# A change to a kernel

A Trainium2 kernel in Tile. Each change is traced through the code before it is run; then its result is given, and at the end why.

## The inputs

From the reference program:

~~~python
D_MODEL = 1024
BATCH = 1
SEQ = 512
DEPTH = 1
NSA_HEADS = 8
NSA_KV_GROUPS = 2
NSA_HEADS_PER_GROUP = NSA_HEADS // NSA_KV_GROUPS
NSA_HEAD_DIM = 64
CMP_BLOCK = 32
CMP_STRIDE = 16
CMP_RATIO = CMP_BLOCK // CMP_STRIDE
CMP_HIDDEN = 256
SLC_BLOCK = 64
SLC_TOPK = 16
WINDOW = 512
Q_BLOCK = 128
GLA_HEADS = 4
GLA_KEY_DIM = 64
GLA_VAL_DIM = 128
GLA_RANK = 16
GLA_TAU = 16.0
GLA_CHUNK = 64
MOE_GROUPS = 4
MOE_EXPERTS_PER_GROUP = 8
MOE_N_EXPERTS = MOE_GROUPS * MOE_EXPERTS_PER_GROUP
MOE_TOPK = 2
MOE_D_FF = 512
ROPE_THETA = 10000.0
EPS = 1e-6
NEG_INF = -1e30
FORCED_SCORE = 1e4
NSA_Q_W = NSA_HEADS * NSA_HEAD_DIM
NSA_KV_W = NSA_KV_GROUPS * NSA_HEAD_DIM
GLA_QK_W = GLA_HEADS * GLA_KEY_DIM
GLA_V_W = GLA_HEADS * GLA_VAL_DIM
IN_SPLITS = (NSA_Q_W,) + (NSA_KV_W,) * 6 + (3 * NSA_HEADS, GLA_QK_W, GLA_QK_W, GLA_V_W, GLA_RANK, GLA_V_W, D_MODEL, D_MODEL)
IN_WIDTH = sum(IN_SPLITS)
kernel_name = "hybrid_nsa_gla_hmoe_block"
~~~

The reference program's inputs, by name, type and shape:

~~~text
x: float32 [1, 512, 1024]
positions: int32 [1, 512]
g_mix: float32 [1, 1024]
w_in: float32 [1, 1024, 4904]
cmp_pos_k: float32 [1, 32, 64]
cmp_w1_k: float32 [1, 2048, 256]
cmp_b1_k: float32 [1, 256]
cmp_w2_k: float32 [1, 256, 64]
cmp_b2_k: float32 [1, 64]
cmp_pos_v: float32 [1, 32, 64]
cmp_w1_v: float32 [1, 2048, 256]
cmp_b1_v: float32 [1, 256]
cmp_w2_v: float32 [1, 256, 64]
cmp_b2_v: float32 [1, 64]
gla_w_a2: float32 [1, 16, 256]
gla_b_a: float32 [1, 256]
gla_norm_g: float32 [1, 512]
w_proj_nsa: float32 [1, 512, 1024]
w_proj_gla: float32 [1, 512, 1024]
w_out: float32 [1, 1024, 1024]
g_ffn: float32 [1, 1024]
w_grp: float32 [1, 1024, 4]
b_grp: float32 [1, 4]
w_exp: float32 [1, 1024, 32]
b_exp: float32 [1, 32]
w_gate: float32 [1, 32, 1024, 512]
w_up: float32 [1, 32, 1024, 512]
w_down: float32 [1, 32, 512, 1024]
g_final: float32 [1024]
~~~

## The kernel

This version passes the check below. Parts that the changes do not touch are left out, as marked.

~~~python
import itertools
import math
from contextlib import ExitStack
import numpy as np
import concourse.bass as bass
import concourse.bacc as bacc
import concourse.tile as tile
from concourse import mybir
from concourse.bass_utils import run_bass_kernel_spmd
F32 = mybir.dt.float32
F32R = mybir.dt.float32r
I32 = mybir.dt.int32
# ... lines 13 to 15 left out
OP = mybir.AluOpType
AX = mybir.AxisListType
PSUM = bass.MemoryType.PSUM
P = 128
T = 512
NT = 4
D = 1024
KD = 8
NE = 32
FF = 512
CAP = 64
EPS = 1e-6
ROOT = D ** -0.5
# ... lines 29 to 39 left out
LEVELS = tuple(range(24, 193, 28))
NSA = (-1, -2, 10, -1, 5, -2, -3, -4, 3, -5, -6, 5, -3, 4, -4, 2, -5, 2, -6, 2, -7, -8, 14, -7, 1, -8, 1,
       -9, -10, 14, -9, 1, -10, 1, -11, -12, 7, -11, 2, -12)
def _w_in_columns():
    r = np.arange
    q = np.concatenate([r(h * 64, h * 64 + 64) for hh in range(4) for h in (hh, hh + 4)])
    chunks = [r(512, 768), r(1304, 1560), r(1560, 1816),
              np.concatenate([r(896, 1024), r(1152, 1280), r(1280, 1304), r(2328, 2344)]),
              r(1816, 2072), r(2072, 2328), r(2344, 2600), r(2600, 2856),
              q[:256], q[256:], np.concatenate([r(768, 896), r(1024, 1152)])]
    chunks += [r(3880 + 256 * i, 4136 + 256 * i) for i in range(4)]
    chunks += [r(2856 + 256 * i, 3112 + 256 * i) for i in range(4)]
# ... lines 52 to 58 stand in the diff
    "M": [("lt", 128), ("wr", 288), ("br", 36), ("i8", 8), ("gffT", 8), ("two", 36)],
}
PK, NPK = {}, {}
for _g, _l in _PACKS.items():
    _o = 0
    for _n, _w in _l:
# ... lines 65 to 67 left out
PK_KEEP = PK["invf"][1]
def _levels():
    return [64, 32, 16, 8, 4, 2, 1]
def build(tc, A, dbg=None):
    nc = tc.nc
    dbg = dbg or {}
    top = ExitStack()
    mm = nc.tensor.matmul
    def pool(name, side, stack=None, **kw):
        return (stack or top).enter_context(tc.tile_pool(name=name, bufs=kw.pop("bufs", 1), side=side,
# ... lines 78 to 83 left out
    nc.sync.dma_start(keep, A["pkE"][:, :PK_KEEP])
    packs = {}
    def cst(n):
        g, o, w = PK[n]
        if g == "E":
            return keep[:, o:o + w] if o < PK_KEEP else packs[g][:, o - PK_KEEP:o - PK_KEEP + w]
        return packs[g][:, o:o + w]
    def load_pack(g, p, tag=None):
        o = PK_KEEP if g == "E" else 0
        packs[g] = p.tile([P, NPK[g] - o], F32, name=tag or "pk" + g)
        nc.sync.dma_start(packs[g], A["pk" + g][:, o:])
# ... lines 95 to 100 left out
    ident = cst("ident")
    E = mybir.EngineType
    Ust = ExitStack()
    upool = pool("upool", "left", Ust)
    Gst = ExitStack()
    gb = pool("decay", "left", Gst)
    r1 = pool("r1", "right")
    wst = pool("wst", "right")
    PSst = ExitStack()
    psz = pool("psz", None, PSst, bufs=2, space=PSUM)
    PS1 = ExitStack()
    psS = pool("psS", None, PS1, bufs=2, space=PSUM)
    psT = pool("psT", None, PS1, bufs=1, space=PSUM)
    psO = pool("psO", None, PS1, bufs=1, space=PSUM)
    uhi = upool.tile([P, KD, T], F32R, name="uhi")
    ulo = upool.tile([P, KD, T], F32R, name="ulo")
    def split(hi, lo, src, lo_engine=nc.vector, gain=None):
        if gain is None:
            nc.scalar.activation(hi, src, AF.Copy)
            lo_engine.tensor_tensor(lo, src, hi.bitcast(F32), op=OP.subtract)
        else:
            nc.scalar.activation(hi, src, AF.Copy, scale=gain)
            nc.vector.scalar_tensor_tensor(lo, src, gain, hi.bitcast(F32), op0=OP.mult, op1=OP.subtract)
    raws = [0]
    def wload(src, K, n, pieces=2, into=None, raws_in=None, gain=None):
        if into:
            hi, lo = (into[0].tile([P, K * n], F32R, name=nm) for nm in into[1:])
        else:
            hi, lo = (wst.tile([P, K * n], F32R, name=nm, bufs=2) for nm in ("whi", "wlo"))
        s = K * n // pieces
        for i in range(pieces):
            c = slice(i * s, (i + 1) * s)
            if raws_in:
                raw = raws_in.tile([P, s], F32, name=f"raw{i}")
            else:
                raw = wst.tile([P, s], F32, name=f"raw{raws[0] % 3}")
# ... lines 137 to 141 left out
    woff = np.cumsum([0] + [1024 * len(c) for c in CHUNKS]).tolist()
    def zload(c, **kw):
        n = len(CHUNKS[c])
        return wload(A["w_in"][woff[c]:woff[c + 1]].rearrange("(p m) -> p m", p=P), KD, n, **kw)
# ... lines 146 to 148 left out
    def z_tok_steps(w, evac, n=256, per=2, into=None):
        hi, lo = w
        for t0 in range(0, NT, per):
            ps = into[t0] if into and t0 in into else psz.tile([P, per, n], F32, name="z")
            for i in range(per):
                ts = slice((t0 + i) * P, (t0 + i + 1) * P)
                for k in range(KD):
                    mm(ps[:, i], uhi[:, k, ts], hi[:, k], start=k == 0, stop=False)
                    mm(ps[:, i], uhi[:, k, ts], lo[:, k], start=False, stop=False)
                    mm(ps[:, i], ulo[:, k, ts], hi[:, k], start=False, stop=k == KD - 1)
                    yield
            evac(t0, ps)
    def z_T_steps(w, half, evac):
        hi, lo = w
        cs = slice(half * P, half * P + P)
        ps = psz.tile([P, T], F32, name="z")
        for k in range(KD):
            mm(ps, hi[:, k, cs], uhi[:, k], start=k == 0, stop=False)
            mm(ps, lo[:, k, cs], uhi[:, k], start=False, stop=False)
            mm(ps, hi[:, k, cs], ulo[:, k], start=False, stop=k == KD - 1)
# ... lines 169 to 196 left out
    for k0, n in FIRST:
        ks = slice(k0, k0 + n)
# ... lines 199 to 219 left out
    for k in range(KD):
        for half in range(2):
            cs = slice(half * P, half * P + P)
# ... lines 223 to 225 left out
    with tc.high_priority(offset=HP):
# ... lines 227 to 246 left out
    tp = psT.tile([P, NT, P], F32, name="T")
    for tt in range(NT):
# ... lines 249 to 277 left out
    cs_ = ep.tile([P, 5, 32], F32, name="cs")
    nc.scalar.activation(sn, ang, AF.Sin)
    nc.scalar.activation(cs_, nn, AF.Sin)
    for tt in range(NT):
# ... lines 282 to 302 left out
    tp = psT.tile([P, NT, P], F32, name="T")
    for tt in range(NT):
# ... lines 305 to 310 left out
        ps = aps[:, hp]
# ... lines 312 to 333 left out
    for half in range(2):
        z_T(w_c1, half, evac_gq)
    X = []
    for kv, half, pe in ((0, 1, "posv"), (1, 0, "posk")):
# ... lines 338 to 352 left out
    with tc.high_priority(offset=HP):
# ... lines 354 to 362 left out
        tp = psT.tile([P, NT, P], F32, name="T")
# ... lines 364 to 371 left out
        vp = psT.tile([P, 64], F32, name="T")
# ... lines 373 to 394 left out
    for half in range(2):
# ... lines 396 to 404 left out
        def f(t0, ps):
            for i in range(2):
                nc.scalar.activation(gvv[:, t0 + i, c0:c0 + 256], ps[:, i], AF.Copy,
                                     scale=rstd[:, t0 + i:t0 + i + 1])
# ... lines 409 to 417 left out
    tp = psT.tile([P, NT, P], F32, name="T")
# ... lines 419 to 456 left out
        ps = psS.tile([P, 8, 2, 64], F32, name="S")
# ... lines 458 to 487 left out
            tp = psT.tile([P, NT, P], F32, name="T")
# ... lines 489 to 494 left out
        def f(t0, ps):
            for i in range(2):
                nc.scalar.activation(Gs[:, t0 + i, c0:c0 + 256], ps[:, i], AF.Copy)
        return f
    def silu_gr(t):
        ts = gp.tile([P, 512], F32, name="tr", bufs=1)
# ... lines 501 to 508 left out
        for half in range(2):
            yield from z_T_steps(w, half, evac)
    def projections():
        todo = [(c, lambda w, e=e: z_tok_steps(w, e)) for c, e in ((4, evac_gv(0)), (5, evac_gv(256)), (6, evac_gr(0)), (7, evac_gr(256)))]
# ... lines 513 to 563 left out
        def f(t, a):
            sp = rp["p"].tile([P, 2, 4, 64], F32R, name="sp", bufs=2)
            a4 = a.rearrange("p (h g) d -> p h g d", g=2)
            nc.scalar.activation(sp[:, :, 0::3], a4, AF.Copy)
            nc.vector.tensor_tensor(sp[:, :, 1:3], a4, sp[:, :, 0::3].bitcast(F32), op=OP.subtract)
            yield
            tp = psT.tile([P, NT, P], F32, name="T")
            s8 = sp.bitcast(F32).rearrange("p h s d -> p (h s d)")
            for j in range(4):
                nc.tensor.transpose(tp[:, j], s8[:, j * P:j * P + P], ident)
            nc.scalar.activation(dst()[:, :, t * P:(t + 1) * P], tp, AF.Copy)
        return f
    def finish_k(t, a):
        ts = slice(t * P, t * P + P)
# ... lines 578 to 582 left out
        tp = psT.tile([P, NT, P], F32, name="T")
# ... lines 584 to 586 left out
        tp = psT.tile([P, NT, P], F32, name="T")
# ... lines 588 to 597 left out
    def ahead_by(n, of=nsa):
# ... lines 599 to 634 left out
    def turned(c):
        tp = psT.tile([P, NT, P], F32, name="T")
        for h in range(4):
            nc.tensor.transpose(tp[:, h], gla[c, "o"][:, h], ident)
        o = oThi[:, :, c * P:c * P + P]
        nc.scalar.activation(o, tp, AF.Copy)
        nc.vector.tensor_tensor(oTlo[:, :, c * P:c * P + P], tp, o.bitcast(F32), op=OP.subtract)
# ... lines 642 to 686 left out
        nc.vector.scalar_tensor_tensor(d, d, 1.0, ps, op0=OP.add, op1=OP.mult)
# ... lines 688 to 694 left out
        nc.vector.scalar_tensor_tensor(d, d, 1.0, ps, op0=OP.add, op1=OP.mult)
# ... lines 696 to 730 left out
        tp = psT.tile([P, NT, P], F32, name="T")
# ... lines 732 to 745 left out
        for tt, br, hp, i, nh, grp in us:
# ... lines 747 to 771 left out
    def transposed(tt, i, nh, pr, grp):
# ... lines 773 to 775 left out
        tp = psT.tile([P, nh * kn, P], F32, name="T")
# ... lines 777 to 780 left out
        if i // nh % 2:
            nc.scalar.activation(dst, tp, AF.Copy)
# ... lines 783 to 791 left out
    def attended(tt):
# ... lines 793 to 796 left out
        nc.scalar.activation(v(oN["hi"]), po_of[tt], AF.Copy)
        nc.vector.tensor_tensor(v(oN["lo"]), po_of[tt], v(oN["hi"]).bitcast(F32), op=OP.subtract)
    ahead_by(16 - FILL0 - (sum(f for f in NSA if f > 0) - 64), gate3)
    fillers = [(lambda i=i: wload(A["w_pg"][i], 4, 512, pieces=4, gain=lambda k: cst("gng")[:, k:k + 1]), lambda w, i=i: proj_steps(w, oThi, oTlo, evac_yb, i))
# ... lines 801 to 803 left out
    def steps():
        yield from gate3
        for i, (_, run) in enumerate(fillers):
            if i + 1 < len(fillers):
                w.append(fillers[i + 1][0]())
            yield from run(w[i])
    todo, done = steps(), [0]
    def fill(upto):
        while done[0] < upto:
            next(todo, None)
            done[0] += 1
    units = []
    for tt in (3, 2, 1, 0):
# ... lines 817 to 821 left out
    first = [n for n, u in enumerate(units) if not n or units[n - 1][0] != u[0]]
# ... lines 823 to 840 left out
    for n, (tt, br, hp, i, nh, grp) in enumerate(units):
        with tc.high_priority(offset=HP):
# ... lines 843 to 845 left out
        with tc.high_priority(offset=HP):
            transposed(tt, i, nh, prs.pop(n), grp)
# ... lines 848 to 854 left out
        if i + nh == 4:
# ... lines 856 to 861 left out
            later.append(fin)
# ... lines 863 to 870 left out
    for i in range(2):
        for _ in proj_steps(wload(A["w_pn"][i], 4, 512), oN["hi"], oN["lo"], evac_ya, i):
# ... lines 873 to 880 left out
    h4 = hpool.tile([P, NT, D], F32, name="h")
    h = [h4[:, t] for t in range(NT)]
    nc.sync.dma_start(h4, A["x"].rearrange("(t p) d -> p t d", p=P))
    W8 = hpool.tile([P, NT, NE // 2, 8], F32R, name="W8")
    val = hpool.tile([P, NT, NE], F32, name="val")
    rstd2 = hpool.tile([P, NT], F32, name="rstd2")
    cint = hpool.tile([P, 1], I32, name="cint")
    wk = pool("work", "right")
    RAst = ExitStack()
    ringA = pool("ring", "right", RAst)
    tiles = [(hpool, f"b{i}", 1, 2) for i in (0, 1)]
    tiles += [(ringA, f"a{i}", 1, 2) for i in (3, 4, 5, 6, 7, 9, 10)] + [(wst, "wlo", 2, 2)] * 2
    EARLY = len(tiles)
    tiles += [(ringA, f"a{i}", 1, 2) for i in range(3)]
    for i in (2, 4):
        tiles += [(wst, "whi", 2, 2)] + [(r1, f"s{j}", 1, 2) for j in (i, (i + 1) % 5)]
# ... lines 897 to 902 stand in the diff
            for k in ks:
                for e in (2 * p, 2 * p + 1):
                    v = A[n][e].rearrange("(p k) f -> p k f", p=P)
                    c = v.shape[1] // 2
                    yield v[:, c * k:c * k + c]
        for p in range(NE // 2):
            yield from rows_of("w_gate", p, range(p > 0, 2))
            yield from rows_of("w_up", p, range(2))
            if p < NE // 2 - 1:
                yield from rows_of("w_gate", p + 1, range(1))
                yield from rows_of("w_down", p, range(2))
        for c0, n in TAIL:
            for e in (NE - 2, NE - 1):
                yield A["w_down"][e].rearrange("(p k) f -> p k f", p=P)[:, :, c0:c0 + n]
    todo = list(pieces())
# ... lines 918 to 923 stand in the diff
        for _ in range(count):
# ... lines 925 to 932 stand in the diff
    def weights():
        taken[0] += 1
        free[0] += 1
        return ready.pop(taken[0] - 1)
    def refill():
        fetch(free[0])
        free[0] = 0
    tokc = wk.tile([P, NT], F32, name="tokc")
    nc.gpsimd.iota(tokc, pattern=[[P, NT]], base=-T, channel_multiplier=1, allow_small_or_imprecise_dtypes=True)
    tokr = wk.tile([P, T], F32, name="tokr")
    nc.gpsimd.iota(tokr, pattern=[[1, T]], base=-T, channel_multiplier=0, allow_small_or_imprecise_dtypes=True)
    for i, f in ((3, 1.0), (7, 0.0)):
        nc.gpsimd.tensor_scalar(W8[:, :, :, i], tokc[:, :, None].to_broadcast([P, NT, NE // 2]), f, 1.0, op0=OP.mult, op1=OP.mult)
    dpool = pool("dram", None, bufs=1, space=bass.MemoryType.DRAM)
    hs = dpool.tile([T, D], F32, name="hs")
    ssq2 = wk.tile([P, NT, 5], F32, name="ssq2")
# ... lines 949 to 953 left out
    vhi = wk.tile([P, 8, P], F32R, name="xb")
    wrs = vhi[:, 4:].rearrange("p a b -> p (a b)")[:, :432].rearrange("p (k n) -> p k n", k=6)
    vhi = vhi[:, :4].rearrange("p (j t) c -> p j t c", j=2)
    vlo = wk.tile([P, 2, 2, P], F32R, name="hdT")
    vT2 = None
    def w_out_done(q, t, ps):
        cq = slice(q * 256, q * 256 + 256)
        d = h[t][:, cq]
        with tc.high_priority(offset=HP):
# ... lines 963 to 966 left out
        with tc.high_priority(offset=HP):
            tp = psT.tile([P, 2, P], F32, name="T")
            for j in range(2):
                nc.tensor.transpose(tp[:, j], d[:, j * P:j * P + P], ident)
            if q < 3:
                hi, lo = (v[:, :, t // 2] for v in (vhi, vlo))
                nc.scalar.activation(hi, tp, AF.Copy)
                nc.vector.tensor_tensor(lo, tp, hi.bitcast(F32), op=OP.subtract)
            else:
                vT = vT2[:, t // 2]
                if t < 2:
                    nc.scalar.activation(vT, tp, AF.Copy)
# ... lines 979 to 987 left out
        for j in range(2):
# ... lines 989 to 994 left out
            else:
                mm(lgs[t], vT[:, j], wr8[:, k], start=False, stop=k == KD - 1, skip_group_check=True)
    loads = ExitStack()
    loads.enter_context(tc.manual_schedule(engines={E.SP}))
    raw_out = []
    for q in range(4):
        w3 = A["w_out"][q].rearrange("p (k n) -> p k n", k=KD)
        if q == 0:
            raw_out.append([wst.tile([P, 4, 256], F32, name=f"raw{i}") for i in (0, 2)])
            for kh in range(2):
                nc.sync.dma_start(raw_out[0][kh], w3[:, 4 * kh:4 * kh + 4])
        else:
            raw = ringA.tile([P, KD, 256], F32, name=f"a{q - 1}")
            nc.sync.dma_start(raw, w3)
            raw_out.append([raw[:, :4], raw[:, 4:]])
    load_pack("M", wst, tag="raw1")
# ... lines 1011 to 1013 left out
    wr8 = cst("wr").rearrange("p (k n) -> p k n", k=KD)
    nc.vector.tensor_tensor(wr8, wr8, cst("gffT")[:, :, None].to_broadcast([P, KD, 36]), op=OP.mult)
    for k, o in enumerate((0, 36)):
        w = wrs[:, :, o:o + 36]
        if k == 0:
# ... lines 1019 to 1029 stand in the diff
    row = lambda i: sm[:, i]
    wide = lambda a, n: a[:, :, None].to_broadcast([P, NT, n])
    tt, red = nc.vector.tensor_tensor, nc.vector.tensor_reduce
    finishing = []
    def advance():
        for g in (finishing[::-1] if q == 3 and kh else list(finishing)):
            if next(g, g) is g:
                finishing.remove(g)
    for q in range(4):
        with tc.manual_schedule(engines={E.PE} if q < 3 else {E.PE, E.Pool}) if True else ExitStack():
            ps2 = [psz.tile([P, 2, 256], F32, name="z") for _ in range(2)]
            for kh in range(2):
                w = wst.tile([P, 2, 4, 256], F32R, name="whi", bufs=2)
# ... lines 1043 to 1045 left out
                for t in (0, 2, 1, 3):
                    ts = slice(t * P, t * P + P)
                    ps = ps2[t // 2][:, t % 2]
                    for k in range(4):
                        mhi, mlo = (m[:, k, ts] for m in Mt[kh])
                        mm(ps, mhi, w[:, 0, k], start=t % 2 == 0 and kh == 0 and k == 0, stop=False, skip_group_check=True)
                        mm(ps, mhi, w[:, 1, k], start=False, stop=False, skip_group_check=True)
# ... lines 1053 to 1059 stand in the diff
                        for tt_ in range(NT):
                            c = tt_ % 2 * 256 + tt_ // 2 * P
                            mm(lgs[tt_], lgTs[:, c:c + P], cst("two")[:72], start=tt_ in (0, 3), stop=False, skip_group_check=True)
                    if kh:
                        finishing.append(w_out_done(q, t, ps))
                        next(finishing[-1])
            while finishing and q == 3:
                advance()
            if q == 3:
                with tc.high_priority(offset=HP):
                    for c in (slice(0, 3), slice(3, 4)):
                        red(row(0)[:, c], ssq2[:, c], axis=AX.X, op=OP.add)
                        nc.gpsimd.tensor_tensor(rstd2[:, c], row(0)[:, c], nhalf[:, c], op=OP.pow)
    ps = psS.tile([P, T], F32, name="S")
# ... lines 1074 to 1077 left out
    tmpr = wk.tile([P, 8, P], F32R, name="xb")
    ltr, onr = tmpr[:, 0], tmpr[:, 1]
    nc.gpsimd.tensor_copy(ltr, cst("lt"))
    nc.gpsimd.tensor_copy(onr, one.to_broadcast([P, P]))
    L = temp(NT, 36)
    for t in range(NT):
        nc.vector.scalar_tensor_tensor(L[:, t], lgs[t], rstd2[:, t:t + 1], cst("br"), op0=OP.mult, op1=OP.add)
    Lg = L[:, :, :4]
    iota = cst("i8")
    def first_max(x, n, m, s1, s2):
        red(m, x, axis=AX.X, op=OP.max)
        tt(s1, x, wide(m, n), op=OP.is_equal)
        nc.vector.scalar_tensor_tensor(s1, s1, -100.0, iota[:, None, :n].to_broadcast([P, NT, n]),
                                       op0=OP.mult, op1=OP.add)
        red(row(1), s1, axis=AX.X, op=OP.min)
        tt(s2, s1, wide(row(1), n), op=OP.is_equal)
# ... lines 1094 to 1098 left out
    gsel = g4[:, 1][:, :, :, None].to_broadcast([P, NT, 4, 8])
# ... lines 1100 to 1108 left out
    tt(e8[:, 2:4], iota[:, None, None].to_broadcast([P, 2, NT, 8]),
       at8[:, :, :2].rearrange("p t c -> p c t")[:, :, :, None].to_broadcast([P, 2, NT, 8]), op=OP.is_equal)
    tt(e8[:, 4], e8[:, 2], e8[:, 3], op=OP.add)
    Sel = tmpr[:, 2].rearrange("p (t g e) -> p t g e", t=NT, g=4)
    over = lambda a: a[:, :, None, :].to_broadcast([P, NT, 4, 8])
# ... lines 1114 to 1116 left out
    rk = psz.tile([P, NT + 1, NE], F32, name="z")
    rkf = rk.rearrange("p t e -> p (t e)")
    mm(rkf[:, :NT * NE], ltr, Sf, start=True, stop=False, skip_group_check=True)
    for t in range(1, NT + 1):
        mm(rkf[:, t * NE:], onr, Sf[:, :(NT + 1 - t) * NE], start=False, stop=t == NT, skip_group_check=True)
# ... lines 1122 to 1125 left out
    tt(row(8), row(7), row(6), op=OP.mult)
# ... lines 1127 to 1134 left out
    for i in range(2):
        for c in range(2):
            nc.gpsimd.tensor_tensor(W8[:, :, :, 4 * i + c].rearrange("p t (g e) -> p t g e", g=4),
                                    parts8[:, i, :, c::2].bitcast(F32)[:, :, None, :].to_broadcast([P, NT, 4, 4]),
                                    g4[:, 1][:, :, :, None].to_broadcast([P, NT, 4, 4]), op=OP.mult)
        nc.gpsimd.tensor_copy(W8[:, :, :, 4 * i + 2], wide(r2[:, i].bitcast(F32), NE // 2))
    slot = cst("slot")
    rows = (slice(0, 64), slice(64, 128))
# ... lines 1143 to 1157 stand in the diff
    nc.vector.tensor_copy(cint, cmax)
    dump("val", val)
    PSst.close()
    PMst = ExitStack()
    pp = pool("psM", None, PMst, space=PSUM)
    while used[0] < SLOTS:
        fetch(1)
# ... lines 1165 to 1197 stand in the diff
        red(s4, tp.rearrange("p i c -> p c i"), axis=AX.X, op=OP.add)
        nc.vector.tensor_copy(cw[:, 1:2], s4[:, 2:3])
        for i in range(2):
            nc.vector.tensor_tensor(cw[rows[i], 0:1], s4[rows[i], i:i + 1], s4[rows[i], 2:3], op=OP.mult)
        idx = None
        if pair > 0:
            idx = wk.tile([P, 1], I32, name="idx", bufs=2)
            nc.vector.tensor_scalar(idx, s4[:, 3:4], float(T), None, op0=OP.add)
        slots[pair] = cw, idx
    def spread(pair):
        nc.vector.tensor_scalar(ohs.rearrange("p t s -> p (t s)"), tokr, slots[pair][0][:, 5:6], None, op0=OP.is_equal)
    def combine(yh, c0):
        cs = slice(c0, c0 + 512)
        for t in range(NT):
            ps = pp.tile([P, 512], F32, name="ccTT"[t], bufs=2)
            for i, y in enumerate(yh):
                mm(ps, ohs[:, t].bitcast(y.dtype), y, start=i == 0, stop=i == len(yh) - 1)
            tt(acc[t][:, cs], acc[t][:, cs], ps, op=OP.add)
    def scaled(y, cw, c0=0):
        hi, lo = (t[:, c0:c0 + y.shape[1]] for t in (yhi, ylo))
        nc.scalar.activation(hi, y, AF.Copy, scale=cw[:, 0:1])
        nc.vector.scalar_tensor_tensor(lo, y, cw[:, 0:1], hi.bitcast(F32), op0=OP.mult, op1=OP.subtract)
        return hi, lo
    oy = wst.tile([P, 2, 512], F32R, name="raw1")
# ... lines 1222 to 1228 stand in the diff
    loads.enter_context(tc.manual_schedule(engines={E.PE}))
    for pair in range(NE // 2):
        last = pair == NE // 2 - 1
        def rest_of(pcw, py, pyh, pair=pair, last=last):
            combine(pyh, 0)
            pyh = scaled(py[:, 512:], pcw)
            yield
            yield
            yield
            combine(pyh, 512)
# ... lines 1239 to 1245 stand in the diff
            if 0 in ks:
                ab[pair, tag] = pp.tile([P, FF], F32, name=tag)
            ps = ab[pair, tag]
            for k in ks:
                if k % 4 == 0:
# ... lines 1251 to 1275 stand in the diff
            cw = slots[pair][0]
            between = rest_of(*before)
            for tag, k in [("g", k) for k in range(4, KD, 2)] + [("u", k) for k in range(0, KD, 2)]:
                up_proj(tag, (k, k + 1))
                next(between, None)
        sl = wk.tile([P, FF], F32, name="pkM")
# ... lines 1282 to 1287 stand in the diff
                pass
            order.close()
        if not last:
            tp = pp.tile([P, 4, P], F32, name="T", bufs=2)
            for j in range(4):
                nc.tensor.transpose(tp[:, j], sl[:, j::4], ident)
            hdT = sl.rearrange("p (j s) -> p j s", j=4)
            nc.vector.tensor_copy(hdT[:, :2], tp[:, :2])
# ... lines 1296 to 1303 stand in the diff
                    w = [weights() for _ in range(2)]
                for half in range(2):
                    hs_ = slice(half * 512, half * 512 + 512)
                    for i in range(2):
                        mm(y[rows[i], hs_], hdT[:, j, rows[i]], w[i][:, j % 2, hs_], start=j == 0, stop=j == 3)
                if j % 2:
                    refill()
                if j == 1 and pair + 2 < NE // 2:
# ... lines 1312 to 1325 stand in the diff
                nc.tensor.transpose(tp, sl[:, j::4], ident)
                if j % 2:
                    nc.scalar.activation(hdT[:, j], tp, AF.Copy)
                else:
                    nc.vector.tensor_copy(hdT[:, j], tp)
            ss3 = wk.tile([P, NT, 3], F32, name="ss3")
            nc.vector.memset(ss3[:, :, 1:2], EPS)
            rs3 = wk.tile([P, 2, NT], F32, name="rs3")
            gh2 = [ringA.tile([P, 2, D], F32, name=n) for n in ("a3", "a4")]
            gh = [gh2[t // 2][:, t % 2] for t in range(NT)]
            def scale_of(t):
                ts = slice(t, t + 1)
                nc.gpsimd.tensor_tensor(rs3[:, 0, ts], rs3[:, 0, ts], ss3[:, t, 2:], op=OP.add)
                nc.gpsimd.tensor_tensor(rs3[:, 1, ts], rs3[:, 0, ts], nhalf[:, ts], op=OP.pow)
                return rs3[:, 1, ts]
            def down(i):
                c0, n = TAIL[i]
                yt = pp.tile([P, n], F32, name="guy"[i])
                w = [weights() for _ in range(2)]
                for j in range(4):
                    for r in range(2):
                        mm(yt[rows[r]], hdT[:, j, rows[r]], w[r][:, j], start=j == 0, stop=j == 3)
                o = slice(c0 % 512, c0 % 512 + n)
                def high():
                    nc.scalar.activation(yhi[:, o], yt, AF.Copy, scale=cw[:, 0:1])
                def low():
                    nc.vector.scalar_tensor_tensor(ylo[:, o], yt, cw[:, 0:1], yhi[:, o].bitcast(F32), op0=OP.mult, op1=OP.subtract)
                return high, low
            def spread_out(i, tags, per):
                c0, n = TAIL[i]
                o = slice(c0 % 512, c0 % 512 + n)
                out = []
                for t in range(NT):
                    if t % per == 0:
                        ps = pp.tile([P, per, n], F32, name=tags[t], **({} if tags[t] in "guy" else dict(bufs=2)))
                    for v, y in enumerate((yhi, ylo)):
                        mm(ps[:, t % per], ohs[:, t].bitcast(y.dtype), y[:, o], start=v == t % per == 0,
                           stop=v == 1 and t % per == per - 1, skip_group_check=True)
                    out.append(ps[:, t % per])
                return out
            def add_of(i, t, ps):
                cs = slice(TAIL[i][0], sum(TAIL[i]))
                tt(acc[t][:, cs], acc[t][:, cs], ps, op=OP.add)
            def square(t, half):
                jk = wk.tile([P, 512], F32, name="pkM")
                nc.scalar.activation(jk, acc[t][:, 512 * half:512 * half + 512], AF.Square, scale=ROOT,
                                     accum_out=ss3[:, t, 2 * half:2 * half + 1])
            def scaled_out(t, r):
                nc.scalar.activation(gh[t][:, :512], gh[t][:, :512], AF.Copy, scale=r)
                nc.vector.scalar_tensor_tensor(gh[t][:, 512:], acc[t][:, 512:], r, gfin[:, 512:], op0=OP.mult, op1=OP.mult)
                nc.sync.dma_start(A["out"][t * P:(t + 1) * P, :], gh[t])
            loads.enter_context(tc.manual_schedule(engines={E.Activation, E.DVE}))
            high, low = down(0)
            high(), low()
            high, low = down(1)
            p0 = spread_out(0, "ccTT", 1)
            high1, low1 = down(2)
            high()
            for t in range(NT):
                add_of(0, t, p0[t])
                nc.gpsimd.tensor_tensor(gh[t][:, :512], acc[t][:, :512], gfin[:, :512], op=OP.mult)
# ... lines 1387 to 1411 left out
    Ost = ExitStack()
    op_ = pool("over", "left", Ost)
    oq = pool("psV", None, Ost, bufs=2, space=PSUM)
    nmax = nc.values_load(cint[0:1, 0:1], min_val=0, max_val=T)
    with tc.If(nmax > CAP):
        wov = op_.tile([P, NT, NE], F32, name="wov")
        w16 = lambda t: t.rearrange("p t (c i) -> p t c i", i=2)
        wf = W8.bitcast(F32)
        wsum = op_.tile([P, NT, NE], F32, name="wsum")
        nc.vector.tensor_tensor(w16(wsum), wf[:, :, :, :2], wf[:, :, :, 4:6], op=OP.add)
        nc.vector.scalar_tensor_tensor(wov, val, CAP - 1000.0, wsum, op0=OP.is_ge, op1=OP.mult)
        vT4 = [wst.tile([P, 4, T], F32, name=n, bufs=2) for n in ("whi", "wlo")]
        vf = r1.tile([P, KD, P], F32, name="s2")
        for t in range(NT):
            hx = wst.tile([P, D], F32, name="raw0")
            nc.sync.dma_start(hx, hs[t * P:(t + 1) * P, :])
            nc.vector.tensor_scalar(vf, hx.rearrange("p (a k) -> p k a", k=KD), rstd2[:, t:t + 1], None, op0=OP.mult)
            for k0 in (0, 4):
                tp = oq.tile([P, NT, P], F32, name="a")
                for k in range(4):
                    nc.tensor.transpose(tp[:, k], vf[:, k0 + k], ident)
                nc.vector.tensor_tensor(vT4[k0 // 4][:, :, t * P:t * P + P], tp,
                                        cst("gff8")[:, k0:k0 + 4, None].to_broadcast([P, 4, P]), op=OP.mult)
        with tc.For_i(0, NE) as e:
            W = {}
            for n, k in (("w_gate", KD), ("w_up", KD), ("w_down", 4)):
                W[n] = op_.tile([P, k, 4096 // k], F32, name=n)
                nc.sync.dma_start(W[n], A[n][bass.ds(e, 1)].rearrange("o (p k) f -> p (o k) f", p=P))
# ... lines 1440 to 1442 left out
            for j in range(4):
                a = oq.tile([P, T], F32, name="a")
                b = oq.tile([P, T], F32, name="b")
                for k in range(KD):
                    mm(a, W["w_gate"][:, k, j::4], vT4[k // 4][:, k % 4], start=k == 0, stop=k == KD - 1)
                for k in range(KD):
                    mm(b, W["w_up"][:, k, j::4], vT4[k // 4][:, k % 4], start=k == 0, stop=k == KD - 1)
                nc.scalar.activation(hd4[:, j], a, AF.Silu)
                nc.vector.tensor_tensor(hd4[:, j], hd4[:, j], b, op=OP.mult)
            for t in range(NT):
                for half in range(2):
                    hs = slice(half * 512, half * 512 + 512)
                    a = oq.tile([P, T], F32, name="a")
                    for j in range(4):
                        mm(a, hd4[:, j, t * P:t * P + P], W["w_down"][:, j, hs], start=j == 0, stop=j == 3)
                    nc.vector.scalar_tensor_tensor(acc[t][:, hs], a, wc[:, t:t + 1], acc[t][:, hs], op0=OP.mult, op1=OP.add)
        gh2 = [r1.tile([P, 2, D], F32, name=n) for n in ("s3", "s4")]
        gh = [gh2[t // 2][:, t % 2] for t in range(NT)]
        for t in range(NT):
            nc.vector.tensor_tensor(gh[t], acc[t], gfin, op=OP.mult)
# ... lines 1463 to 1465 left out
            nc.sync.dma_start(A["out"][t * P:(t + 1) * P, :], gh[t])
    Ost.close()
    top.close()
def pack(inputs):
    f = lambda n: np.ascontiguousarray(np.asarray(inputs[n]))
    x = f("x")[0]
    d = {"x": x, "xT": np.ascontiguousarray(x.T.reshape(KD, P, T).transpose(1, 0, 2))}
    w_in = f("w_in")[0]
    d["w_in"] = np.concatenate([np.ascontiguousarray(
        w_in[:, c].reshape(KD, P, len(c)).transpose(1, 0, 2)).reshape(-1) for c in CHUNKS])
    pos = f("positions")[0]
    pi = np.zeros((P, 5), pos.dtype)
    pi[:, :4] = pos.reshape(NT, P).T
    for g in range(2):
        pi[64 + g * 31:64 + g * 31 + 31, 4] = pos[16 * np.arange(31) + 31]
    d["pos"] = pi
    wpn = f("w_proj_nsa")[0].reshape(2, 4, 64, D).transpose(0, 2, 1, 3).reshape(P, 4, D)
    halves = lambda w: np.ascontiguousarray(np.stack([w[:, :, :512], w[:, :, 512:]])).reshape(2, P, -1)
    d["w_pn"] = halves(wpn)
    d["w_pg"] = halves(f("w_proj_gla")[0].reshape(4, P, D).transpose(1, 0, 2))
    wo = f("w_out")[0].reshape(KD, P, 4, 256).transpose(2, 1, 0, 3)
    d["w_out"] = np.ascontiguousarray(wo).reshape(4, P, -1)
    for n in "kv":
        d["w1" + n] = np.ascontiguousarray(f("cmp_w1_" + n)[0].reshape(16, P, 256).transpose(1, 0, 2))
    pk = {g: np.zeros((P, n), np.float32) for g, n in NPK.items()}
    def put(n, a):
        g, o, w = PK[n]
        a = np.asarray(a)
        pk[g][:a.shape[0], o:o + w] = a.reshape(a.shape[0], w)
    put("gmix", f("g_mix")[0].reshape(KD, P).T)
    put("ba", f("gla_b_a")[0].reshape(2, P).T)
    for n in "kv":
        put("pos" + n, f("cmp_pos_" + n)[0].reshape(16, 2, 64).transpose(1, 2, 0).reshape(P, 16))
        put("b2" + n, np.repeat(f("cmp_b2_" + n), P, 0))
        put("w2" + n, f("cmp_w2_" + n)[0].reshape(2, P, 64).transpose(1, 0, 2))
    put("b1", np.repeat(np.stack([f("cmp_b1_v")[0], f("cmp_b1_k")[0]]), 64, 0))
    put("wa2", np.concatenate([f("gla_w_a2")[0]] * 3))
# ... lines 1503 to 1508 stand in the diff
    put("hmask", np.stack([i < 64, i >= 64], 1))
    half = np.arange(32, dtype=np.float32) / np.float32(32)
    inv = (np.float32(1) / np.float32(10000.0) ** half).astype(np.float32)
    put("invf", np.repeat(inv[None], P, 0))
    row = i % 62
    put("rowmask", np.stack([row < 31, row >= 31], 1))
    put("scan", np.repeat((np.arange(T) % P != 0)[None], P, 0))
    n62 = np.arange(62) % 31
    ok = (16 * n62[None, None] + 31) <= (np.arange(NT)[None, :, None] * P + i[:, None, None])
    put("cmpm", np.where(ok, 0.0, BIG).astype(np.float32))
    put("ok0", ok[:, 0])
    cm = np.zeros((P, T), np.float32)
    cm[:, 384:] = np.where(i[None] <= i[:, None], 0.0, BIG)
    put("cm", cm)
    put("gng", f("gla_norm_g")[0].reshape(4, P).T)
    put("lt", i[:, None] < i[None])
    put("slot", np.repeat(np.arange(64)[None] - 1000.0, P, 0))
    put("i8", np.repeat(np.arange(8)[None] * 1.0, P, 0))
    put("two", np.concatenate([np.eye(36)] * 2))
    for g, a in pk.items():
# ... lines 1529 to 1535 stand in the diff
    nc = bacc.Bacc("TRN2", target_bir_lowering=False, num_devices=1,
                   dynamic_dma_scratch_size=1024)
    A = {n[3:]: nc.dram_tensor(n, a.shape, mybir.dt.from_np(a.dtype), kind="ExternalInput").ap()
         for n, a in arrays.items()}
    A["out"] = nc.dram_tensor("out", (T, D), F32, kind="ExternalOutput").ap()
    with tile.TileContext(nc, schedule_with_timeline_sim=True) as tc:
        build(tc, A)
    r = run_bass_kernel_spmd(nc, [arrays], core_ids=[0])
    return r.results[0]["out"].reshape(1, T, D)
~~~

## The check

Each version is built for the chip and then run in the instruction-level simulator with its race detector on. The run must end, and the outputs must be finite and agree with the reference within bounds. A version can fail by a data race, a semaphore race, a deadlock, NaN or inf, wrong values, a read of memory that it has not written, or a refusal by the build. The simulator fills memory that was never written with NaN and refuses most reads of bytes that still belong to an earlier tile. Tile gives a tile its slot at its first write; tiles of one tag take their slots in the order in which the code first writes them, while other ready work may be reordered; a deadlock over slots is found when the kernel is built. The race detector takes semaphore waits and drains, with what follows from them, as order. Queue order serves between TensorE's matmuls and transposes, except in the row-tile case below; on another engine it does not order a compute instruction's write after an earlier compute instruction's read, whatever the distance. It also counts as data races, when nothing orders them, two engines on one PSUM bank and 32-partition quadrant, reads included; two matmuls from different row tiles of one tiling mode into one bank and quadrant; and two Pool instructions in which different Q7 cores both read or both write the same 16 partitions, the cores being counted from each operand's start partition. A wait on an engine's compute instruction covers its earlier compute instructions. Most reads of SBUF or PSUM bytes last written under another tensor's name are refused, padding included.

## Change 1, to the kernel above

~~~diff
--- before.py
+++ after.py
@@ -52,7 +52,7 @@
     return chunks
 CHUNKS = _w_in_columns()
 _PACKS = {
-    "E": [("gmix", 8), ("ident", 128), ("slot", 64), ("gff8", 8), ("none", 8), ("invf", 32), ("rowmask", 2), ("posv", 16), ("posk", 16),
+    "E": [("gmix", 8), ("ident", 128), ("slot", 64), ("gff8", 8), ("gfT", 8), ("invf", 32), ("rowmask", 2), ("posv", 16), ("posk", 16),
           ("b1", 256), ("b2v", 64), ("b2k", 64), ("w2v", 128), ("w2k", 128)],
     "G": [("ba", 2), ("hmask", 2), ("wa2", 256), ("scan", 512)],
     "A": [("cmpm", 248), ("ok0", 62), ("cm", 512), ("gng", 4)],
@@ -897,6 +897,11 @@
     tiles[EARLY:EARLY] = [(r1, "s5", 1, 2), (r1, "s1", 1, 2)]
     SLOTS = len(tiles)
     ring = []
+    class Parts:
+        def __init__(self, tiles, n):
+            self.tiles, self.n = tiles, n
+        def __getitem__(self, at):
+            return self.tiles[at[1] // self.n][(at[0], at[1] % self.n) + at[2:]]
     TAIL = ((0, 512), (512, 256), (768, 256))
     def pieces():
         def rows_of(n, p, ks):
@@ -918,6 +923,12 @@
     ready, at, used, taken, free = {}, [0], [0], [0], [0]
     def load(i, t):
         k, n = todo[i].shape[1:]
+        if isinstance(t, tuple):
+            both = [x[:, :k // 2 * n].rearrange("p (k f) -> p k f", k=k // 2) for x in t]
+            for j, x in enumerate(both):
+                nc.sync.dma_start(x, todo[i][:, k // 2 * j:k // 2 * (j + 1)])
+            ready[i] = Parts(both, k // 2)
+            return
         ready[i] = t[:, :k * n].rearrange("p (k f) -> p k f", k=k)
         nc.sync.dma_start(ready[i], todo[i])
     def fetch(count=1):
@@ -925,8 +936,12 @@
             if at[0] == len(todo):
                 return
             if used[0] == len(ring) and tiles:
-                p_, tag, b, n = tiles.pop(0)
-                ring.append(p_.tile([P, n * 1024], F32, name=tag, bufs=b))
+                place = tiles.pop(0)
+                if len(place) == 2:
+                    ring.append(tuple(p_.tile([P, 1024], F32, name=tag) for p_, tag in place))
+                else:
+                    p_, tag, b, n = place
+                    ring.append(p_.tile([P, n * 1024], F32, name=tag, bufs=b))
             load(at[0], ring[used[0] % SLOTS])
             at[0] += 1
             used[0] += 1
@@ -1019,11 +1034,12 @@
             nc.scalar.activation(w, wr8[:, :6], AF.Copy)
         else:
             nc.vector.tensor_tensor(w, wr8[:, :6], wrs[:, :, :36].bitcast(F32), op=OP.subtract)
-    tmp, used_ = wk.tile([P, D], F32, name="xa"), [0]
+    tmp, used_ = [wk.tile([P, 512], F32, name=n) for n in ("xl", "xh")], [0, 0]
     def temp(*shape):
         n = math.prod(shape)
-        t = tmp[:, used_[0]:used_[0] + n]
-        used_[0] += n
+        i = int(used_[0] + n > 512)
+        t = tmp[i][:, used_[i]:used_[i] + n]
+        used_[i] += n
         names = " ".join("abc"[:len(shape)])
         return t.rearrange(f"p ({names}) -> p {names}", **dict(zip("abc", shape)))
     sm = temp(9, NT)
@@ -1053,7 +1069,7 @@
                         mm(ps, mlo, w[:, 0, k], start=False, stop=kh == 1 and k == 3, skip_group_check=True)
                     advance()
                     if q == 3 and kh and t == 0:
-                        lgTs = tmp[:72, 512:]
+                        lgTs = tmp[1][:72]
                         nc.vector.tensor_copy(lgTs, lgT)
                         vT2 = wk.tile([P, 2, 2, P], F32, name="hdT")
                     if q == 3 and kh and t == 2:
@@ -1143,15 +1159,16 @@
     fl2 = lambda t: t.rearrange("p a b -> p (a b)")
     def ranks(c):
         nc.vector.scalar_tensor_tensor(val[:, :, c], S4[:, :, c], -1000.0, rk[:, :NT, c], op0=OP.mult, op1=OP.add)
-    def one_hot(quad):
-        oh = wst.tile([P, NT, 4, CAP], F32R, name="raw2")
-        for t in range(NT):
-            tt(oh[:, t], slot[:, None, :].to_broadcast([P, 4, CAP]),
-               val[:, t, 4 * quad:4 * quad + 4][:, :, None].to_broadcast([P, 4, CAP]), op=OP.is_equal)
-        return oh
+    def one_hot(oh, pair, ts=slice(0, NT)):
+        n = ts.stop - ts.start
+        tt(oh[:, ts], slot[:, None, None, :].to_broadcast([P, n, 2, CAP]),
+           val[:, ts, 2 * pair:2 * pair + 2][:, :, :, None].to_broadcast([P, n, 2, CAP]), op=OP.is_equal)
     with tc.high_priority(offset=HP), tc.manual_schedule(engines={E.DVE}):
         ranks(slice(0, 4))
-        oh = one_hot(0)
+        ohp = [wk.tile([P, NT, 2, CAP], F32R, name=n) for n in ("pkM", "hdT")]
+        one_hot(ohp[0], 0, slice(0, 2))
+        one_hot(ohp[0], 0, slice(2, NT))
+        one_hot(ohp[1], 1)
         ranks(slice(4, NE))
     cmax = wk.tile([P, 1], F32, name="cmax")
     red(cmax, rk[:, NT], axis=AX.X, op=OP.max)
@@ -1165,33 +1182,34 @@
     for t in range(NT):
         nc.sync.dma_start(hs[t * P:(t + 1) * P, :], h[t])
     def gather_rows(pair):
-        nc.gpsimd.indirect_dma_start(out=rows_in, out_offset=None, in_=hs[:, :],
+        nc.gpsimd.indirect_dma_start(out=rows_f, out_offset=None, in_=hs[:, :],
                                      in_offset=bass.IndirectOffsetOnAxis(ap=slots[pair][1][:, :1], axis=0),
                                      bounds_check=T - 1, oob_is_err=False)
     def turn_rows(pair):
-        xs[pair] = wk.tile([P, KD, P], F32, name="x" + "ab"[pair % 2])
         tp = pp.tile([P, KD, P], F32, name="y")
         for k in range(KD):
-            nc.tensor.transpose(tp[:, k], rows_in[:, k::KD], ident)
+            nc.tensor.transpose(tp[:, k], rows_f[:, k::KD], ident)
         return tp
-    def turned(pair, tp):
-        for ks in ((slice(0, 4), slice(4, 8)) if pair == 0 else (slice(0, 8),)):
-            nc.vector.tensor_tensor(xs[pair][:, ks], tp[:, ks], cst("gff8")[:, ks, None].to_broadcast([P, ks.stop - ks.start, P]), op=OP.mult)
+    def turned(pair, tp, half):
+        x = wk.tile([P, 4, P], F32, name="x" + "lh"[half])
+        xs.setdefault(pair, []).append(x)
+        ks = slice(4 * half, 4 * half + 4)
+        nc.vector.tensor_tensor(x, tp[:, ks], cst("gff8")[:, ks, None].to_broadcast([P, 4, P]), op=OP.mult)
     def first_rows():
         for half in range(2):
             cs = slice(half * 512, half * 512 + 512)
             ps = pp.tile([P, 512], F32, name="cT"[half], bufs=2)
             for t in range(NT):
-                mm(ps, fl2(oh[:, t, :2]).bitcast(F32), h[t][:, cs], start=t == 0, stop=t == NT - 1)
+                mm(ps, fl2(ohp[0][:, t]).bitcast(F32), h[t][:, cs], start=t == 0, stop=t == NT - 1)
             if half == 0:
-                nc.scalar.activation(rows_in[:, cs], ps, AF.Copy)
+                nc.scalar.activation(rows_f[:, cs], ps, AF.Copy)
             else:
-                nc.vector.tensor_copy(rows_in[:, 512:768], ps[:, :256])
-                nc.scalar.activation(rows_in[:, 768:], ps[:, 256:], AF.Copy)
+                nc.vector.tensor_copy(rows_f[:, 512:768], ps[:, :256])
+                nc.scalar.activation(rows_f[:, 768:], ps[:, 256:], AF.Copy)
     def slots_of(pair):
         tp = pp.tile([P, 2, 4], F32, name="c", bufs=2)
         for t in range(NT):
-            mm(tp.rearrange("p i c -> p (i c)"), fl2(oh[:, t, pair % 2 * 2:pair % 2 * 2 + 2]), W8[:, t, pair],
+            mm(tp.rearrange("p i c -> p (i c)"), fl2((ohp[pair] if pair < 2 else ohr)[:, t]), W8[:, t, pair],
                start=t == 0, stop=t == NT - 1)
         cw = wk.tile([P, 6], F32, name="cw", bufs=4)
         s4 = cw[:, 2:]
@@ -1222,7 +1240,9 @@
     ohs, yhi = oy[:, 0].rearrange("p (t s) -> p t s", t=NT), oy[:, 1]
     ylo = None
     acc = h
-    rows_in = wst.tile([P, D], F32, name="raw0")
+    rows_in = wst.tile([P, D], F32R, name="raw0")
+    rows_f = rows_in.bitcast(F32)
+    ohr = rows_in[:, :512].rearrange("p (t e c) -> p t e c", t=NT, e=2)
     before = None
     slots, xs = {}, {}
     ab, halves = {}, {}
@@ -1239,7 +1259,8 @@
             if not last:
                 tp = turn_rows(pair + 1)
                 spread(pair)
-                turned(pair + 1, tp)
+                turned(pair + 1, tp, 0)
+                high.append(tp)
                 return
             spread(pair)
         def up_proj(tag, ks, pair=pair):
@@ -1251,25 +1272,32 @@
                     halves[tag] = [weights() for _ in range(2)]
                 w = halves[tag]
                 for i in range(2):
-                    mm(ps[rows[i]], xs[pair][:, k, i * CAP:i * CAP + CAP], w[i][:, k % 4], start=k == 0, stop=k == KD - 1)
+                    mm(ps[rows[i]], xs[pair][k // 4][:, k % 4, i * CAP:i * CAP + CAP], w[i][:, k % 4], start=k == 0, stop=k == KD - 1)
                 if k % 4 == 3:
                     refill()
-        order = ExitStack()
-        if pair == NE // 2 - 2:
-            gfin = wst.tile([P, D], F32, name="raw2")
-            nc.sync.dma_start(gfin, A["gfin"])
+        order, high = ExitStack(), []
+        if last:
+            gfin = wst.tile([P, D], F32, name="raw0")
+            for half in range(2):
+                ps = pp.tile([P, 4, P], F32, name="c", bufs=2)
+                for j in range(4):
+                    mm(ps[:, j], cst("gfT")[:, 4 * half + j:4 * half + j + 1].to_broadcast([P, P]), ident, start=True, stop=True)
+                nc.scalar.activation(gfin[:, half * 512:half * 512 + 512], ps.rearrange("p j c -> p (j c)"), AF.Copy)
         if pair == 0:
             order.enter_context(tc.manual_schedule(engines={E.Activation, E.DVE}))
         if pair == 0:
             first_rows()
-            turned(0, turn_rows(0))
+            tp = turn_rows(0)
+            turned(0, tp, 0)
+            turned(0, tp, 1)
             slots_of(0)
             slots_of(1)
             gather_rows(1)
             for tag, k in [("g", k) for k in range(0, KD, 2)] + [("u", k) for k in range(0, KD, 2)]:
                 up_proj(tag, (k, k + 1))
                 if (tag, k) == ("u", 4):
-                    turned(1, turn_rows(1))
+                    high.append(turn_rows(1))
+                    turned(1, high[0], 0)
             cw = slots[0][0]
             ylo = wk.tile([P, 512], F32R, name="hdT")
         else:
@@ -1282,6 +1310,9 @@
         nc.scalar.activation(sl, ab[pair, "g"], AF.Silu, scale=cw[:, 1:2])
         if not last:
             tt(sl, sl, ab[pair, "u"], op=OP.mult)
+            turned(pair + 1, high[0], 1)
+            if pair + 2 < NE // 2:
+                one_hot(ohr, pair + 2)
             up_proj("g", range(4), pair + 1)
         else:
             for _ in between:
@@ -1296,8 +1327,6 @@
             nc.scalar.activation(hdT[:, 2:], tp[:, 2:], AF.Copy)
             if 0 < pair < NE // 2 - 2:
                 slots_of(pair + 2)
-            if pair == 0:
-                oh = one_hot(1)
             y = pp.tile([P, D], F32, name="y")
             for j in range(4):
                 if j % 2 == 0:
@@ -1312,14 +1341,12 @@
                     if pair == 0:
                         slots_of(2)
                     gather_rows(pair + 2)
-                    if pair % 2 and pair + 3 < NE // 2:
-                        oh = one_hot((pair + 3) // 2)
             if pair == 0:
                 spread(0)
             order.close()
             before = (cw, y, scaled(y[:, :512], cw))
         else:
-            hdT = wk.tile([P, 4, P], F32, name="xb")
+            hdT = wk.tile([P, 4, P], F32, name="xl")
             for j in range(4):
                 tt(sl[:, j::4], sl[:, j::4], ab[pair, "u"][:, j::4], op=OP.mult)
                 tp = pp.tile([P, P], F32, name="Tc"[j % 2], bufs=2)
@@ -1503,6 +1530,7 @@
     put("wr", np.concatenate([f("w_grp")[0], f("w_exp")[0]], 1).reshape(KD, P, 36).transpose(1, 0, 2))
     put("gff8", f("g_ffn")[0].reshape(P, KD))
     put("gffT", f("g_ffn")[0].reshape(KD, P).T)
+    put("gfT", f("g_final").reshape(KD, P).T)
     put("br", np.repeat(np.concatenate([f("b_grp")[0], f("b_exp")[0]])[None], P, 0))
     i = np.arange(P)
     put("ident", np.eye(P))
@@ -1529,7 +1557,6 @@
         d["pk" + g] = a
     for n in ("w_gate", "w_up", "w_down"):
         d[n] = f(n)[0]
-    d["gfin"] = np.repeat(f("g_final")[None], P, 0)
     return d
 def kernel(**inputs):
     arrays = {"in_" + n: a for n, a in pack(inputs).items()}
~~~

### Trace

1. Hunks in order. Pack E: `none` becomes `gfT`, width 8. Ring: a `Parts` class, a tuple branch in `load`, a two-tile branch in `fetch`. Scratch: `tmp` goes from one `xa` tile to `xl` and `xh` of 512 columns each, and `lgTs` becomes `tmp[1][:72]`. One-hots: `raw2` quads become `ohp` (wk tags `pkM`, `hdT`) for pairs 0 and 1. Rows: `rows_in` becomes F32R, read as `rows_f`. `turned` writes halves `xl`/`xh`; `slots_of` reads `ohp` or `ohr`. `ohr` is the first 512 columns of `rows_in` (tag `raw0`). `gfin` moves from `raw2`, loaded in pair 14 by DMA, to `raw0`, built in the last pair by matmuls on PSUM tag `c`. The old `oh = one_hot(...)` calls go. The last `hdT` moves from `xb` to `xl`. The host packs `gfT` and drops `d["gfin"]`.

2. Pack E. Does `gfT` stay resident until pair 15? It precedes `invf`, and `PK_KEEP = PK["invf"][1]`, so `cst("gfT")` returns a slice of `keep`. Widths are equal, so no offset moves. `f("g_final").reshape(KD, P).T` has shape [128, 8], with element [p, k] = g[128k + p].

3. Ring branches. Does any `tiles` entry have length 2? All printed entries, `(hpool, f"b{i}", 1, 2)` through `(r1, "s1", 1, 2)`, have length 4. The tuple branch and `Parts` are never reached, and `SLOTS` is unchanged.

4. Scratch. `sm = temp(9, NT)` takes 36 columns of `tmp[0]`. `L` takes 144. A request that would pass 512 goes to `tmp[1]`. `lgTs` covers columns 0 to 511 of `tmp[1]` on 72 partitions, the same half as before, and Tile tracks those accesses as one tile. Some `temp` calls are left out, so the exact total cannot be formed; smaller requests still fall back into `tmp[0]`.

5. One-hots for pairs 0 and 1. `one_hot(ohp[0], 0, slice(0, 2))` has n = 2, so output, slot broadcast and val broadcast are all [P, 2, 2, 64]; the second call covers t = 2, 3. `first_rows` and `slots_of(0)` read `ohp[0]` before `sl` (tag `pkM`) is first written. `slots_of(1)` reads `ohp[1]` before `ylo` (tag `hdT`) is first written. Both slots free through PE work that precedes their next writers.

6. Half-width x with a single buffer. Can `xl` for pair + 1 be needed while pair still reads its own? For pair ≥ 1 the loop is g4, g6, u0, u2, u4, u6, with one `next(between)` after each. `rest_of` has three yields, so the fourth `next`, after u2 (k = 2, 3), runs `turn_rows(pair + 1)` and `turned(pair + 1, tp, 0)`. All reads of `xs[pair][0]` are behind it: g0–3 ran at the previous pair's end, and u0–3 are done. The `xh` half comes after u6 (k = 6, 7). In pair 0 the trigger is `("u", 4)`, also after u3. The single slots suffice.

7. PSUM `y`. `tp` (two banks) is now held until `turned(pair + 1, high[0], 1)`. The next `y` is written by down matmuls later in PE order. That DVE read needs only earlier PE work, so no cycle arises. Before `turn_rows`, the old `py` is read by `scaled(py[:, 512:], pcw)`, which is also earlier.

8. `ohr` inside `rows_in`. In pair 1, `turn_rows(2)` reads `rows_f`, `one_hot(ohr, 3)` writes columns 0–511, `slots_of(3)` reads them, and `gather_rows(3)` overwrites the rows. Pair 0 follows the same order with `slots_of(2)` at j == 1. Pair 13 builds index 15, and pair 14 builds none. The gather skips rows with idx = T, which leaves 0/1 values in an empty slot's row. These are finite, and the row's scale `cw[:, 1:2]` is 0. All accesses are to one tile, so the tile name does not change.

9. `gfin` values. The stationary operand is a column broadcast to [P, P] and the moving operand is `ident`, so out[m, n] = g[128(4·half + j) + n]. The four blocks are disjoint columns of one bank, each started and stopped alone. `first_mm` clears bits and not data, as the Trainium skill's PSUM page says. Values and banks are right.

10. `gfin` slot. `gfin = wst.tile([P, D], F32, name="raw0")` follows `rows_in` under one tag. `pool` defaults to `bufs=1`, and neither call passes `bufs`. At pair 15 `rows_in` has had its last reader, `turn_rows(15)` in pair 14, so `gfin` gets the slot. Who takes `raw0` next? In the overflow branch, `hx = wst.tile([P, D], F32, name="raw0")` is first written by `nc.sync.dma_start(hx, hs[...])`. That write needs the release of `gfin`.

11. When is `gfin` released? After all its accessors. The branch ends with `nc.vector.tensor_tensor(gh[t], acc[t], gfin, op=OP.mult)`, which stands after `hx` in the code. Could that read run ahead of `hx`? It takes `acc[t]`, updated in the `For_i` from matmul results that depend on `vT4`, which is filled from `vf`, which is computed from `hx`. So `hx` waits for `gfin`'s release, that release waits for the final multiply, and that multiply waits for `hx`. Previously `gfin` sat in `raw2`, which the printed branch lines do not take. Could a left-out line give `gfin` a new tile? The diff drops `d["gfin"]`, so a reload through `A["gfin"]` has no source, and no printed line rebinds the name.

12. Does it matter that the branch may never run? The instructions under `tc.If` are traced and given slots whenever the kernel is built, so the circular wait is met there regardless of `nmax`.

13. Remaining place: the last `hdT` in `xl`. Its first write follows u0–3 of pair 15, the last readers of that `xl`, so it closes.

14. Weighing. The halves of x, `ohr` and the one-hot buffers hold. The one certain fault is the `raw0` slot held by `gfin` across the overflow branch, where `hx` needs it first. It is met at build time, before any simulation, on every schedule. The forecast is a deadlock over slots.

Verdict before the run: it deadlocks (chance of passing: 4 in 100).

### Result

The version deadlocked.

~~~text
DeadlockException: Deadlock detected!
Tile raw0_6977 (needed by I-6978, InstDMACopy from kernel.py::1454) is waiting for a slot of tag 'raw0' (without tag= or offset=, a tile's tag is its name) of pool 'wst' (bufs=1); all of that tag's slots are held by raw0_6727.
If the tiles on a line above must be live at the same time, raise bufs= for their tag or give some of them another tag.
  line 1568, in kernel: with tile.TileContext(nc, schedule_with_timeline_sim=True) as tc:
~~~

## Trying a fix

Steps 10 to 12 found this: `raw0_6977` is `hx`, first written by DMA `I-6978`, and `raw0_6727` is `gfin`, holding the one slot in `wst` (bufs=1). `hx` needs another tag; `raw2`, vacated by the change, lets `gfin` stay where the change moved it.

~~~diff
--- before.py
+++ after.py
@@ -1451,5 +1451,5 @@
         vf = r1.tile([P, KD, P], F32, name="s2")
         for t in range(NT):
-            hx = wst.tile([P, D], F32, name="raw0")
+            hx = wst.tile([P, D], F32, name="raw2")
             nc.sync.dma_start(hx, hs[t * P:(t + 1) * P, :])
             nc.vector.tensor_scalar(vf, hx.rearrange("p (a k) -> p k a", k=KD), rstd2[:, t:t + 1], None, op0=OP.mult)
~~~

No printed line holds `raw2` past the `w_out` stage, and the kernel before the change kept `gfin` there through the branch, so a left-out user is unlikely. The tag already has a 1024-column tile, so no space is added, and each `hx` waits only for its predecessor's reader. The risk left is a second fault that the build error hid, in the x halves, `ohr` or the `gfin` matmuls; the orders printed for them look sound. Chance of passing: 85 in 100.

The patched version was refused by the build.

~~~text
DOES NOT COMPILE: [INTERNAL_ERROR] [NCC_INLA001] Unhandled exception with message: === BIR verification failed ===
Reason: Instruction output is consumed by FP32r matmult I-4779 but is not rounded to FP32r
Instruction: I-4643
Opcode: Activation
Instruction Source: (Activation: I-4643)Source Kernel "kernel:"File "kernel.py",line 1205
Output index: 0
Argument AP:
Access Pattern: [[1024,128],[1,512]]
Offset: 0
Memory Location: {raw0_4633}@SB<0,167904>(128x4096)#Internal DebugInfo: <raw0_4633||[128, 1024]>
[cut]
~~~

### A second try, on top of the first

The slot deadlock is gone: the build now reaches BIR verification, where a fault that it hid shows. Activation `I-4643` at line 1205 writes `[[1024,128],[1,512]]` at offset 0 of `raw0_4633`: that is `nc.scalar.activation(rows_f[:, cs], ps, AF.Copy)` for half 0, through the F32 view of `rows_in`. The change put `ohr` on those same 512 columns, and `slots_of` feeds it as F32R with `W8` to a matmul, `I-4779`. The verifier does not credit the one-hot write between them. The text after it is cut. Rounding the rows would alter token data, and `gather_rows` writes them by DMA as well. So the reader must change: both operands of the `slots_of` matmul have to be F32 views, as `first_rows` already reads `ohp[0]`. No other printed matmul reads `rows_in` as F32R.

~~~diff
--- before.py
+++ after.py
@@ -1210,5 +1210,5 @@
         tp = pp.tile([P, 2, 4], F32, name="c", bufs=2)
         for t in range(NT):
-            mm(tp.rearrange("p i c -> p (i c)"), fl2((ohp[pair] if pair < 2 else ohr)[:, t]), W8[:, t, pair],
+            mm(tp.rearrange("p i c -> p (i c)"), fl2((ohp[pair] if pair < 2 else ohr)[:, t]).bitcast(F32), W8[:, t, pair].bitcast(F32),
                start=t == 0, stop=t == NT - 1)
         cw = wk.tile([P, 6], F32, name="cw", bufs=4)
~~~

With F32 views on both sides, no printed FP32r matmul consumes `rows_in`, so the activation and the gather may write it unrounded. One-hot products with `W8` stay exact enough, and shapes, tiles and order are untouched. Views of slices are bitcast elsewhere in the same way. The risks are another refusal behind the cut text and a numeric or race fault not yet simulated, since no run has started so far. Chance of passing: 80 in 100.

The patched version passed the check.

The run confirms that both patches together pass; it was not a run on a chip. They cure both faults and add no order. The second gives up the F32R form of the `slots_of` matmul, for `ohp` of pairs 0 and 1 too, though the message concerned `raw0`. "So the reader must change" says too much: a tile for `ohr` apart from the rows would also part the two uses, though no such version was run. The text does not show whether the check's inputs enter the overflow branch, so the pass shows that the build accepts `hx` in `raw2`, and not that its loads were run. The tuple branches and `Parts` stay unused.

## Why change 1 failed

Two rules decide the case. A slot under a tag goes to the next tile only after the last access to its present one, as the message and Tile's slot handling give it; here that last access depends on the tile that waits. The second is the build's: an activation's output that it counts as consumed by an FP32r matmul must be written rounded to FP32r, as the second message states; the overlap of `ohr` with the rows comes from the code. In the code's order the one-hot write covers those columns before `slots_of` reads them, so the second refusal does not show that the matmul would have read a wrong value.

Before the change both were met. `gfin` sat in `raw2`, and the last reader of `rows_in` under `raw0` ran in pair 14, so `hx` found its slot free. The one-hots had an F32R tile of their own, and `rows_in` was plain F32, read by transposes and by no F32R matmul.

On a chip. The build stops while the instructions are being ordered, so no program exists and nothing reaches a chip.

The trace in hindsight. The forecast of a deadlock was right, and steps 10 to 12, which decided it, hold. Step 11 met left-out lines in the branch and reasoned that none reassigns `gfin`; the message agrees. The result settles step 12: the build met the branch's tiles without any run.

Step 14 was false where it said that `ohr` holds, and the slot was not the only fault. Step 8 had followed the order of accesses to `rows_in` and not the dtypes through which each one goes, and the build refused just that tile once the deadlock was gone. The patched version passed, which supports the value and ordering claims of steps 5 to 9 for the check's inputs, with F32 reads in `slots_of`. It gives no total for the `temp` calls that step 4 left open, though they fitted.

To carry over. When a long-lived tile moves to another tag with one slot, list every later tile of that tag, including those inside a conditional block at the kernel's end, and check that the moved tile's last read does not depend on one of them, and that the moved tile is not used inside a conditional block in which one of them is first written. When one tile comes to serve two uses, check also the dtype through which each writer and each matmul takes it.
